# A change to a kernel

A Trainium2 kernel in Tile. Each change is traced through the code before it is run; then its result is given, and at the end why.

## The inputs

From the reference program:

~~~python
D_MODEL = 1024
BATCH = 1
SEQ = 512
DEPTH = 2
DEC_BATCH = 8
DEC_SEQ = 8
PAST_LEN = 2048
PAGE_SIZE = 128
N_META = 16
D_FF = 2816
SSD_HEADS = 8
SSD_HEAD_DIM = 64
SSD_INNER = SSD_HEADS * SSD_HEAD_DIM
SSD_GROUPS = 2
SSD_STATE = 64
SSD_CONV = 4
SSD_CONV_DIM = SSD_INNER + 2 * SSD_GROUPS * SSD_STATE
CHUNK = 128
SB_HEADS = 8
SB_HEAD_DIM = 64
SB_WIDTH = SB_HEADS * SB_HEAD_DIM
BLOCK_Q = 128
D_MIX = SSD_INNER + SB_WIDTH
IN_COLS = SSD_INNER + SSD_CONV_DIM + SSD_HEADS + 3 * SB_WIDTH
EPS = 1e-6
kernel_name = 'hymba_ssd_stickbreaking_macaron_step'
~~~

The reference program's inputs, by name, type and shape:

~~~text
x_prompt: float32 [1, 512, 1024]
x_sample: float32 [8, 8, 1024]
cache_k: float32 [2, 160, 128, 8, 64]
cache_v: float32 [2, 160, 128, 8, 64]
state_ssm: float32 [2, 8, 8, 64, 64]
state_conv: float32 [2, 8, 3, 768]
page_table: int32 [8, 16]
meta_tokens: float32 [16, 1024]
norm_ffn1: float32 [2, 1024]
ffn1_w_gu: float32 [2, 1024, 5632]
ffn1_w_down: float32 [2, 2816, 1024]
norm_mix: float32 [2, 1024]
w_in: float32 [2, 1024, 2824]
conv_w: float32 [2, 4, 768]
conv_b: float32 [2, 768]
dt_bias: float32 [2, 8]
A_log: float32 [2, 8]
D_skip: float32 [2, 8]
ssd_norm: float32 [2, 512]
q_norm: float32 [2, 64]
k_norm: float32 [2, 64]
sb_bias: float32 [2, 8]
sb_out_norm: float32 [2, 512]
w_out: float32 [2, 1024, 1024]
norm_ffn2: float32 [2, 1024]
ffn2_w_gu: float32 [2, 1024, 5632]
ffn2_w_down: float32 [2, 2816, 1024]
~~~

## The kernel

This version passes the check below. Parts that the changes do not touch are left out, as marked.

~~~python
from contextlib import ExitStack, contextmanager, nullcontext
import numpy as np
import concourse.bass as bass
import concourse.tile as tile
from concourse import mybir
F32 = mybir.dt.float32
F32R = mybir.dt.float32r
BF16 = mybir.dt.bfloat16
I32 = mybir.dt.int32
AF = mybir.ActivationFunctionType
ALU = mybir.AluOpType
PSUM = bass.MemoryType.PSUM
DRAM = bass.MemoryType.DRAM
D = 1024
KD = 8
DFF = 2816
NTOK = 592
NPHYS = 160
BIG = -30000.0
FAR = -1e20
CHUNKS = [(0, 16), (16, 128), (144, 128), (272, 128), (400, 128), (528, 64)]
def const_arrays():
    p = np.arange(128)
    f = np.float32
    a32 = np.arange(32)
    c = {}
    c["ident"] = np.eye(128)
    c["ones"] = np.ones((128, 1))
    c["half"] = p[:, None] // 64 == np.arange(32)[None, :]
    o8 = np.zeros((128, 64))
    q64 = np.arange(64)
    same = q64[:, None] // 8 == q64[None, :] // 8
    o8[:64] = same
    c["one8"] = o8
    c["srep"] = p[:, None] % 32 == p[None, :] % 32
    a16 = np.arange(16)[None, :]
    c["sel16"] = (p[:, None] % 8 == a16 % 8) & (p[:, None] // 32 % 2 == a16 // 8)
    c["mko"] = ((p[:, None] // 8) % 4 == np.arange(4)[None, :])
    sm = np.zeros((128, 8))
    sm[:64] = q64[:, None] // 8 == np.arange(8)[None, :]
    c["seqm"] = sm
    dsel = np.zeros((128, 8))
    for h in range(8):
        dsel[h, h] = 1.0
        dsel[32 + h, h] = 1.0
    c["dsel"] = dsel
    c["koff"] = ((p % 8) * 16)[:, None]
    c["voff"] = ((p % 32) * 4)[:, None]
    c["kt16"] = np.broadcast_to(np.arange(16)[None, :], (128, 16))
    return {k: np.ascontiguousarray(v.reshape(128, -1)).astype(f) for k, v in c.items()}
def mask_arrays():
    p = np.arange(128)
    q64 = np.arange(64)
    same = q64[:, None] // 8 == q64[None, :] // 8
    m = {}
    m["id"] = np.eye(128)
    m["ns"] = np.where(p[None, :] < p[:, None], 0.0, FAR)
    m["nd"] = np.where(p[:, None] <= p[None, :], 0.0, BIG)
    r = p[:, None] % 32
    m["n4"] = np.where(np.arange(32)[None, :] < r, 0.0, BIG)
    n8s = np.zeros((128, 64))
    n8d = np.zeros((128, 64))
    n8s[:64] = np.where(same & (q64[None, :] < q64[:, None]), 0.0, BIG)
    n8s[64:] = n8s[:64]
    n8d[:64] = np.where(same & (q64[:, None] <= q64[None, :]), 0.0, BIG)
    m["n8s"] = n8s
    m["n8d"] = n8d
    m["tri"] = p[:, None] <= p[None, :]
    t8 = np.zeros((128, 64))
    t8[:64] = same & (q64[:, None] <= q64[None, :])
    m["tri8"] = t8
    return {k: v.astype(np.float32) for k, v in m.items()}
def pack(d):
    off, o = {}, 0
    for k, v in d.items():
        off[k] = (o, v.shape[1])
        o += v.shape[1]
    return off, np.ascontiguousarray(np.concatenate(list(d.values()), 1))
ORDER = "dts conv k z scan kfin vout P0-8 P8-10 P10-12 mix newk tail kout xload".split()
PRI = {"gemm": 508, "scan": 0, "kfin": 1140, "newk": 2458, "dts": 0, "gemm:k": 0, "gemm:conv": 199, "gemm:wo": 693, "tail": 799, "gemm:z": 1391}
UNIT = {
# ... lines 82 to 88 left out
class Kern:
    def __init__(self, tc, ctx, I, O, CA, CM):
        self.tc, self.nc, self.I, self.O = tc, tc.nc, I, O
        self.CA, self.CM = CA, CM
        pool = lambda name, bufs, **kw: ctx.enter_context(tc.tile_pool(name=name, bufs=bufs, **kw))
        self.cp = pool("cp", 1)
        self.ap = pool("ap", 14)
        self.xp = pool("xp", 1)
        self.hp_ = pool("xh", 16)
        self.wp = pool("wp", 3)
        self.tp = pool("tp", 6)
        self.kv = pool("kv", 2)
        self.sm = pool("sm", 2)
# ... lines 102 to 107 left out
    def cst(self, shape, name, dt=F32):
        return self.cp.tile(shape, dt, name=name)
    def act(self, name, shape=None, dt=F32):
        return self.ap.tile(shape or [128, NTOK], dt, name=name, tag="a")
    def tmp(self, name, shape=None, dt=F32):
        return self.tp.tile(shape or [128, 620], dt, name=name, tag="t")
    XTAGS = ["dec", "dec", "hx", "hx", "e2", "xd", "xe", "yt"]
    def hidden(self, name):
        self.nh = (getattr(self, "nh", 0) + 1) % 16
        if self.nh < 2:
            return self.kv.tile([128, NTOK], F32R, name=name, tag="kn", bufs=6)
        return self.ap.tile([128, NTOK], F32R, name=name, tag="a")
    def ssd(self, name, shape, tag=None):
        tag = tag or name
        return self.xp.tile(shape, F32, name=name, tag=tag, bufs=self.XTAGS.count(tag))
    def xtiles(self):
        self.X = [self.xp.tile([128, NTOK], F32, name=f"x{k}", tag=t, bufs=self.XTAGS.count(t))
                  for k, t in enumerate(self.XTAGS)]
    def half(self, name, dt=F32R, shape=None):
        return self.hp_.tile(shape or [128, NTOK], dt, name=name, tag="xh")
    def small(self, name, shape, dt=F32, bufs=None):
        return self.sm.tile(shape, dt, name=name, tag=name, bufs=bufs)
    WIDE, NARROW, PAST = ("g", "pm", "g", "pm", "g", "sc"), ("g",), ("sc", "pw", "po")
    def bank(self, name, shape=None, cycle=None):
        cycle = cycle or self.cycle
        self.turn += 1
        tag = cycle[self.turn % len(cycle)]
        pool = {"g": self.pg, "pm": self.pm}.get(tag, self.pq)
        return pool.tile(shape or [128, 512], F32, name=name, tag=tag)
    def pair(self, name, cycle=None):
        return [self.bank(f"{name}{h}", None, cycle) for h in range(2)]
    def own(self, tag, shape):
        return self.pq.tile(shape, F32, name=tag, tag=tag)
    def mis(self, shape, name="mis"):
        return self.pm.tile(shape, F32, name=name, tag="pm")
    @contextmanager
    def together(self, after=()):
        self.grp, self.after = [], list(after)
        yield
        g, self.grp = self.grp, None
        sync, order = (mybir.DependencyInfo(c, mybir.DependencyReason.DATA)
# ... lines 149 to 158 left out
        of = lambda i: [a.bass_ap.tensor.name for a in i.ins if getattr(a, "bass_ap", None) is not None]
        own = set(of(first))
        need = [w for t in dict.fromkeys(t for i in g[1:] for t in of(i)) if t not in own for w in self.writers.get(t, [])[-8:]]
        for w in dict.fromkeys(need):
            self.tc.add_manual_dep(first, w, sync, reason="together")
        for i in self.after:
            self.tc.add_manual_dep(first, i.name, order, reason="together")
        for x, y in zip(g, g[1:]):
            self.tc.add_manual_dep(y, x.name, order, reason="together")
    def mm(self, *a, **k):
        if not self.grp:
            i = self.nc.tensor.matmul(*a, **k).ins
        else:
            with self.tc.high_priority(100000):
                i = self.nc.tensor.matmul(*a, **k).ins
        if self.grp is not None:
            self.grp.append(i)
        return i
    def cols(self, c0, n):
        self.c0, self.n = c0, n
        self.c1 = c0 + 2 * n
    def hv(self, t):
        return t[:, self.c0:self.c1].rearrange("p (a n) -> p a n", a=2)
    def each(self, ps, t):
        tv = self.hv(t)
        return [(ps[h][:, 0:self.n], tv[:, h, :]) for h in range(2)]
    def times_r(self, ps, t, P=128):
        tv, rv = self.hv(t), self.hv(self.R)
        for h in range(2):
            self.nc.vector.tensor_tensor(tv[0:P, h, :], ps[h][0:P, 0:self.n], rv[0:P, h, :], ALU.mult)
    def setup(self):
        nc, I = self.nc, self.I
        off, arr = self.CA
        w = arr.shape[1]
        call = self.call = self.cst([128, w], "call")
        nc.sync.dma_start(call[:, 0:129], I["c_const"][:, 0:129])
        for k, (o, n) in off.items():
            setattr(self, "c_" + k, call[:, o:o + n])
        self.ident = self.c_ident
        self.identr = self.cst([128, 128], "identr", F32R)
        nc.vector.tensor_copy(self.identr, self.ident)
        self.flows, self.hold, self.wait_done, self.gn, self.gl, self.gi = [], False, [], "", "", 0
        self.eps = self.cst([128, 1], "eps")
        nc.vector.memset(self.eps, 1e-6)
        self.XH, self.XL = [None] * KD, [None] * KD
        self.cols(0, 296)
        self.par = self.cst([128, 128], "par")
        self.pcol = {}
        self.params(0, ("norm_ffn1", "norm_mix", "norm_ffn2"))
        self.load_x()
        self.norm_end()
    def params(self, r0, names):
        nc, I = self.nc, self.I
        pr = self.tmp("prow")
        r = 0
        for nm in names:
# ... lines 215 to 218 left out
            else:
                src = I[nm].rearrange("l j (k p) -> (l j k) p", p=128) if nm == "conv_w" else \
                    I[nm].rearrange("l (k p) -> (l k) p", p=128)
                n = src.shape[0]
                nc.sync.dma_start(pr[r:r + n, 0:128], src)
            self.pcol[nm] = (r0 + r, n // 2)
# ... lines 225 to 228 left out
    def setup_rest(self):
        nc, I = self.nc, self.I
        w = self.call.shape[1]
        nc.sync.dma_start(self.call[:, 129:w], I["c_const"][:, 129:w])
        self.params(48, ("conv_w", "conv_b", "ssd_norm", "sb_out_norm", "q_norm", "k_norm"))
        off, arr = self.CM
        n = off["tri"][0]
        mall = self.cst([128, n], "mall", BF16)
        self.trir = self.cst([128, 192], "trir", F32R)
        for o, m, dst in ((0, n, mall), (n, 192, self.trir)):
            mt = self.tmp("mt")
            nc.sync.dma_start(mt[:, 0:m], I["c_mask"][:, o:o + m])
            nc.vector.tensor_copy(dst, mt[:, 0:m])
# ... lines 242 to 244 left out
        self.tri = self.trir.bitcast(F32)
        dk = self.tmp("dk")
        nc.sync.dma_start(dk[0:8, 0:2], I["D_skip"].rearrange("l (j h) -> (l j) h", h=2))
        d2 = self.tmp("d2")
        nc.vector.tensor_copy(d2[0:8, 0:128].rearrange("p (h d) -> p h d", h=2),
                              dk[0:8, 0:2].unsqueeze(2).to_broadcast([8, 2, 64]))
        dpt = self.mis([128, 8], "dpt")
        nc.tensor.transpose(dpt, d2[0:8, 0:128], self.ident[0:8, 0:8])
        self.dcol = self.cst([128, 8], "dcol")
        nc.vector.tensor_copy(self.dcol, dpt)
        self.hp = self.cst([128, 48], "hp")
        for i, nm in enumerate(("dt_bias", "A_log", "sb_bias")):
            nc.sync.dma_start(self.hp[:, i * 16:(i + 1) * 16],
                              I[nm].rearrange("l h -> (l h)").partition_broadcast(128))
        self.nA = self.cst([128, 16], "nA")
        nc.scalar.activation(self.nA, self.hp[:, 16:32], AF.Exp)
        nc.vector.tensor_scalar(self.nA, self.nA, -1.0, None, ALU.mult)
        self.nb = self.cst([128, 16], "nb")
        nc.vector.tensor_scalar(self.nb, self.hp[:, 32:48], -1.0, None, ALU.mult)
        self.b8 = self.cst([128, 16], "b8")
        nc.vector.tensor_scalar(self.b8, self.hp[:, 32:48], 8.0, None, ALU.mult)
        self.bq = self.cst([128, 8], "bq")
        for h in range(4):
            v = self.hp[32 * h:32 * h + 32, 32:48].rearrange("p (x h) -> p x h", h=4)[:, :, h]
            nc.vector.tensor_copy(self.bq[32 * h:32 * h + 32, 0:4], v)
            nc.vector.tensor_scalar(self.bq[32 * h:32 * h + 32, 4:8], v, -1.0, None, ALU.mult)
        self.bt4 = self.cst([128, 8], "bt4")
        for m in range(4):
            v = self.hp[32 * m:32 * m + 32, 32:48].rearrange("p (l m h) -> p l m h", l=2, h=2)[:, :, m, :]
            o = self.bt4[32 * m:32 * m + 32, :].rearrange("p (s l h) -> p s l h", s=2, l=2)
            nc.vector.tensor_copy(o[:, 0], v)
            nc.vector.tensor_scalar(o[:, 1], v, -1.0, None, ALU.mult)
        ptk = self.cst([128, 8], "ptk", I32)
        ptv = self.cst([128, 32], "ptv", I32)
        pt = I["page_table"]
        for g in range(16):
            nc.sync.dma_start(ptk[8 * g:8 * g + 8, :], pt[:, g].partition_broadcast(8))
        ptr = pt.rearrange("b (a x) -> x (b a)", x=4)
        for x in range(4):
            nc.sync.dma_start(ptv[32 * x:32 * x + 32, :], ptr[x].partition_broadcast(32))
        kf = self.cst([128, 8], "kf")
        vf = self.cst([128, 32], "vf")
        nc.vector.tensor_copy(kf, ptk)
        nc.vector.tensor_copy(vf, ptv)
        nc.vector.tensor_scalar(kf, kf, 128.0, self.c_koff, ALU.mult, ALU.add)
        nc.vector.tensor_scalar(vf, vf, 128.0, self.c_voff, ALU.mult, ALU.add)
        nc.vector.tensor_scalar(kf, kf, 0.5, None, ALU.mult)
        nc.vector.tensor_scalar(vf, vf, 0.5, None, ALU.mult)
        self.kidx, self.vidx = [], []
        for l in range(2):
            ki = self.cst([128, 8, 8], f"ki{l}", I32)
            nc.vector.scalar_tensor_tensor(ki, kf.unsqueeze(2).to_broadcast([128, 8, 8]), float(l * NPHYS * 64),
                                           self.c_kt16[:, 0:8].unsqueeze(1).to_broadcast([128, 8, 8]),
                                           ALU.add, ALU.add)
            vi = self.cst([128, 32, 2], f"vi{l}", I32)
            nc.vector.scalar_tensor_tensor(vi, vf.unsqueeze(2).to_broadcast([128, 32, 2]), float(l * NPHYS * 64),
                                           self.c_kt16[:, 0:2].unsqueeze(1).to_broadcast([128, 32, 2]),
                                           ALU.add, ALU.add)
            self.kidx.append(ki)
            self.vidx.append(vi)
        self.kflat = I["cache_k"].rearrange("l n (x k) h d -> (l n x) (k h d)", k=2)
        self.vflat = I["cache_v"].rearrange("l n (x k) h d -> (l n x) (k h d)", k=2)
        self.QBD = [self.cst([128, 16, 4, 8], f"qbd{i}") for i in range(1)]
        for t in self.QBD:
            nc.gpsimd.memset(t, 0.0)
        self.Cbd = [self.cst([128, 2, 128], f"cbd{i}") for i in range(1)]
        for t in self.Cbd:
            nc.gpsimd.memset(t, 0.0)
        self.car = [self.cst([128, 128], f"car{i}") for i in range(2)]
        self.tot = [self.cst([128, 128], f"tot{i}") for i in range(2)]
        for t in self.car + self.tot:
            nc.gpsimd.memset(t, 1.0)
        self.dtw = [self.cst([128, 4, 40], f"dtw{h}", F32R) for h in range(2)]
        for t in self.dtw:
            nc.gpsimd.memset(t.bitcast(F32), 0.0)
        self.zero = self.cst([128, 1], "zero")
        nc.gpsimd.memset(self.zero, 0.0)
    def pcl(self, nm, l, k):
        c, per = self.pcol[nm]
        c += l * per + k
        return self.par[:, c:c + 1]
    def load_x(self):
        nc, I = self.nc, self.I
        self.xtiles()
        src = [(I["meta_tokens"], 16, 0)]
        xp = I["x_prompt"][0]
# ... lines 331 to 333 left out
        toks = [(self.kv.tile([128, 1024], F32, name="xt", tag="kn", bufs=6), n, c) for _, n, c in src]
# ... lines 335 to 339 left out
        for k in range(KD):
# ... lines 341 to 346 left out
            if k == 0:
                self.split0 = self.split(self.raw0, 4, 0)
            self.norm_tile(k, "norm_ffn1", 0, nc.gpsimd if k in (1, 3, 5) else nc.vector,
                           None if k % 2 else nc.gpsimd)
    def store_y(self, h):
        nc = self.nc
        for b in range(5):
# ... lines 354 to 358 left out
            dst = self.O["y_prompt"][0, b * 128:(b + 1) * 128, :] if b < 4 else \
                self.O["y_sample"].rearrange("b t d -> (b t) d")
            y = self.tmp("y", [128, 512])
            if b % 2:
                nc.scalar.activation(y[0:n, :], ps[0:n, :], AF.Copy)
# ... lines 364 to 366 left out
    def split_f(self, src, k):
        nc = self.nc
        a, b = self.c0, self.c1
        self.XH[k], self.XL[k] = self.half("mh"), self.half("ml")
        nc.scalar.activation(self.XH[k][:, a:b], src[:, a:b], AF.Copy)
        nc.vector.tensor_tensor(self.XL[k][:, a:b], src[:, a:b], self.XH[k][:, a:b].bitcast(F32), ALU.subtract)
    def norm_tile(self, k, nm, l, eng=None, sqeng=None):
# ... lines 374 to 379 left out
        nc.vector.scalar_tensor_tensor(self.XL[k][:, a:b], x[:, a:b], gain, self.XH[k][:, a:b].bitcast(F32),
                                       ALU.mult, ALU.subtract)
        sq = self.tmp("sq")
        if sqeng:
            sqeng.tensor_tensor(sq[:, a:b], x[:, a:b], x[:, a:b], ALU.mult)
        else:
            nc.scalar.activation(sq[:, a:b], x[:, a:b], AF.Square)
        if k == 0:
            self.acc = sq
        elif k == KD - 1:
            self.sq = sq
        else:
            (eng or nc.vector).tensor_tensor(self.acc[:, a:b], self.acc[:, a:b], sq[:, a:b], ALU.add)
    def groups(self):
        return [self.c0 + 128 * i for i in range(4)] + [self.c1 - 128]
    def sums(self, A, B, x, w, t, sel):
        n = self.c1 - self.c0 - 512
        for p, c, m in ((A, self.c0, 512), (B, self.c0 + 512, n)):
            self.nc.tensor.matmul(p[w * x:w * x + w, 0:m], sel, t[:, c:c + m], start=True, stop=True)
            yield
    def by_token(self, A, B, wait):
        nc = self.nc
        n = self.c1 - self.c0
        s = self.tmp("sums")
        nc.scalar.activation(s[:, 0:512], A, AF.Copy)
        nc.scalar.activation(s[:, 512:n], B[:, 0:n - 512], AF.Copy)
        for _ in range(wait):
            yield
        for i in range(4):
            nc.tensor.transpose(A[:, 128 * i:128 * i + 128], s[:, 128 * i:128 * i + 128], self.ident)
            yield
        nc.tensor.transpose(B, s[:, n - 128:n], self.ident)
        yield
    def tok(self, nm, dt=F32, n=8, bufs=1):
        return self.small(nm, [128, 5, 8], dt, bufs)[:, :, 0:n]
    def gather_sums(self, A, B, n, w):
        nc = self.nc
        v = self.tok("rv", n=n)
        pA, pB = A.rearrange("p (g c) -> p g c", c=128), B.unsqueeze(1)
        for p, o in ((pA, v[:, 0:4]), (pB, v[:, 4:5])):
            if w:
                u = p[:, :, ::w]
                k = 128 // w
                s = self.tok("rs", n=4)[:, 0:p.shape[1]]
                nc.vector.tensor_copy(s[:, :, 0:k], u)
                while k > n:
                    k //= 2
                    d = o if k == n else s[:, :, 0:k]
                    nc.vector.tensor_tensor(d, s[:, :, 0:2 * k:2], s[:, :, 1:2 * k:2], ALU.add)
            else:
                nc.vector.tensor_copy(o.rearrange("p g (m u) -> p g m u", u=2),
                                      p.rearrange("p g (m c) -> p g m c", c=32)[:, :, :, 0:2])
        return v
    def rsqrt(self, v, n, inv):
        nc = self.nc
        y, w, hi, lo = self.tok("ry", n=n), self.tok("rw", n=n), self.tok("rhi", F32R, n), self.tok("rlo", F32R, n)
        nc.vector.tensor_scalar(v, v, inv, 1e-6, ALU.mult, ALU.add)
        nc.vector.tensor_scalar(y.bitcast(I32), v.bitcast(I32), -0.5, float(0x5f3759df), ALU.mult, ALU.add)
        for _ in range(3):
            nc.vector.tensor_tensor(w, y, y, ALU.mult)
            nc.vector.scalar_tensor_tensor(w, w, -0.5, v, ALU.mult, ALU.mult)
            nc.vector.scalar_tensor_tensor(y, w, 1.5, y, ALU.add, ALU.mult)
        nc.vector.tensor_copy(hi, y)
        nc.vector.tensor_tensor(lo, y, hi.bitcast(F32), ALU.subtract)
        return y, (hi, lo, y)
    def spread(self, out, r, i, j, w):
        n = 128 // w
        parts, one = (r[0:2], self.identr) if w == 1 else (r[2:3], self.ident)
        for x, part in enumerate(parts):
            for u in range(w):
                self.mm(out[n * u:n * u + n], part[:, i, j + u:j + u + 1].to_broadcast([128, n]), one,
                        start=(x == 0), stop=(x == len(parts) - 1), skip_group_check=True)
            yield
    def spread_all(self, r, j, w, A, B):
        for i in range(4):
            yield from self.spread(A[:, 128 * i:128 * i + 128], r, i, j, w)
        yield from self.spread(B, r, 4, j, w)
    def both(self, A, B, t):
        a, b = self.c0, self.c1
        return [(A, t[:, a:a + 512]), (B[:, 128 - (b - a - 512):128], t[:, a + 512:b])]
    def factor(self, squares, inv, wait):
        nc = self.nc
        R = self.R = self.cp.tile([128, NTOK], F32, name="R", tag="R")
        rt = self.rt = self.small("rt", [128, 5, 1], bufs=1)
        def flow():
            for _ in range(wait[0]):
                yield
            A, B = self.own("po", [128, 512]), self.own("pw", [128, 128])
            w = 128 // len(squares)
            for x, s in enumerate(squares):
                yield from self.sums(A, B, x, w, s, self.c_ones.to_broadcast([128, w]))
            yield from self.by_token(A, B, wait[1])
            y, r = self.rsqrt(self.gather_sums(A, B, 1, w), 1, inv)
            nc.vector.tensor_copy(rt, y)
            for _ in range(wait[2]):
                yield
            yield from self.spread_all(r, 0, 1, A, B)
            for p, o in self.both(A, B, R):
                nc.scalar.activation(o, p, AF.Copy)
            self.hold = False
        self.hold = True
        self.flows.append(flow())
    def norm_end(self):
        self.factor([self.acc, self.sq], 1.0 / D, (8, 0, 20))
        self.acc = self.sq = None
    def raw(self, src, r0, nk, c0, ncol):
        t = self.wp.tile([128, 4, 256], F32, name="raw", tag="raw", bufs=3)
        self.nc.sync.dma_start(t[:, 0:nk, 0:ncol],
                               src[r0:r0 + nk * 128, c0:c0 + ncol].rearrange("(k p) c -> p k c", p=128))
        return t
    def split(self, t, nk, j):
        nc = self.nc
        hi = self.wp.tile([128, 4, 128], F32R, name="whi", tag="whi", bufs=3)
        lo = self.wp.tile([128, 4, 128], F32R, name="wlo", tag="wlo", bufs=3)
        s = t[:, 0:nk, j * 128:(j + 1) * 128]
        nc.scalar.activation(hi[:, 0:nk], s, AF.Copy)
        nc.vector.tensor_tensor(lo[:, 0:nk], s, hi[:, 0:nk].bitcast(F32), ALU.subtract)
        return hi, lo
    def mm3(self, ps, hi, lo, nk, XH, XL, first, last):
        nc = self.nc
        for h in range(2):
            for k in range(nk):
                for i, (w, x) in enumerate(((hi, XH[k]), (hi, XL[k]), (lo, XH[k]))):
                    nc.tensor.matmul(ps[h][:, 0:self.n], w[:, k, :], self.hv(x)[:, h, :],
                                     start=(first and k == 0 and i == 0),
                                     stop=(last and k == nk - 1 and i == 2))
                    self.step()
    def step(self):
        for f in list(self.flows):
            if next(f, self) is self:
                self.flows.remove(f)
    def drain(self):
        while self.flows:
            self.step()
    def ahead(self, what=None, unit=None):
        if not self.p0:
            return nullcontext()
        now = self.tc.cur_priority - self.p0
        u = UNIT.get(f"{what or self.gn}{unit}") if unit is not None else None
        if u is not None:
            return self.tc.high_priority(now - u)
        if what and unit is not None:
            return nullcontext()
        d = PRI.get(what) if what else PRI.get("gemm:" + self.gn, PRI["gemm"])
        return nullcontext() if d is None else self.tc.high_priority(max(0, now - d))
    def gemm(self, src, r0, nk, c0, XH, XL, done, wide=2):
        kcs = []
        k = 0
        while k < nk:
            n = min(4, nk - k)
            kcs.append((k, n))
# ... lines 531 to 536 left out
        def part(k, n, m, ps):
            if k not in raws:
                raws[k] = self.raw0 or self.raw(src, r0 + k * 128, n, c0, wide * 128)
                self.raw0 = None
            with self.ahead(None, base + m):
                hi, lo = self.split0 or self.split(raws[k], n, m)
                self.split0 = None
            self.mm3(ps, hi, lo, n, XH[k:], XL[k:], k == 0, k + n == nk)
        wait = self.wait_done
        for m in range(wide):
            ps = self.pair("g")
            for k, n in kcs:
                part(k, n, m, ps)
            wait.append((done, m, ps))
            if not self.hold:
                with self.ahead(None, base + m):
                    for f, i, p in wait:
                        f(i, p)
                wait.clear()
    def ffn(self, wgu, wdn, after, between=None):
        nc = self.nc
        a, b = self.c0, self.c1
        R = self.R
        XH, XL = list(self.XH), list(self.XL)
        for j0, nj in ((0, 8), (8, 8), (16, 6)):
            HH, HL, gs = [], [], []
            def gate(m, ps):
                g = self.tmp("gs")
                self.times_r(ps, g)
                nc.scalar.activation(g[:, a:b], g[:, a:b], AF.Silu)
                gs.append(g)
            def up(m, ps):
                u = self.tmp("us")
                self.times_r(ps, u)
                nc.vector.tensor_tensor(u[:, a:b], u[:, a:b], gs.pop(0)[:, a:b], ALU.mult)
                hh, hl = self.hidden("hh"), self.hidden("hl")
                nc.scalar.activation(hh[:, a:b], u[:, a:b], AF.Copy)
                nc.vector.tensor_tensor(hl[:, a:b], u[:, a:b], hh[:, a:b].bitcast(F32), ALU.subtract)
                HH.append(hh)
                HL.append(hl)
# ... lines 577 to 580 left out
            for mp in range(4):
                def down(mi, ps):
                    x = self.X[2 * mp + mi]
                    for p, v in self.each(ps, x):
                        nc.vector.scalar_tensor_tensor(v, p, 0.5, v, ALU.mult, ALU.add)
                    if j0 == 16:
                        after(2 * mp + mi)
# ... lines 588 to 590 left out
    def mixer(self, l):
        nc, I, O = self.nc, self.I, self.O
        win = I["w_in"][l]
        R = self.R
        XH, XL = list(self.XH), list(self.XL)
        spill = self.dr.tile([KD, 128, NTOK], F32, name=f"spill{l}")
# ... lines 597 to 599 left out
        S = {}
# ... lines 601 to 607 left out
        OT = q
        c0 = self.c0, self.n
        c1 = (16, 288) if l == 1 else c0
        def heads_k():
            S["k"] = self.heads(win, 1800, "k")
        def gate():
            self.cols(*c1)
            self.gate_in(win)
            self.cols(*c0)
        def mix():
            self.cols(*c1)
            self.gates()
            self.mix_ssd()
            self.cols(*c0)
        def xload():
            self.xtiles()
            for k in range(KD):
                nc.sync.dma_start(self.X[k], spill[k])
# ... lines 626 to 640 left out
        def odone(m, ps):
            x = self.X[m]
            for p, v in self.each(ps, x):
                nc.vector.tensor_tensor(v, p, v, ALU.add)
        MH, ML = list(self.XH), list(self.XL)
        for mp in range(4):
            self.gemm(wo, 0, 4, mp * 256, MH, ML, lambda m, ps: odone(2 * mp + m, ps))
        nc.vector.tensor_tensor(self.oP, self.oP, self.tn, ALU.mult)
        nc.vector.tensor_tensor(self.oP, self.oP, self.on, ALU.add)
        for m in range(4):
            nc.vector.tensor_copy(OT[m][:, 512:528], self.tail[:, m, :])
# ... lines 652 to 655 left out
        MH, ML = list(self.XH), list(self.XL)
        def last(m, ps):
            t = self.tmp("ot")
            self.times_r(ps, t)
            x = self.X[m]
            a, b = self.c0, self.c1
            nc.vector.tensor_tensor(x[:, a:b], x[:, a:b], t[:, a:b], ALU.add)
            self.norm_tile(m, "norm_ffn2", l, nc.gpsimd)
        for mp in range(4):
            self.gemm(wo, 512, 4, mp * 256, MH[4:], ML[4:], lambda m, ps, mp=mp: last(2 * mp + m, ps))
        self.norm_end()
    def queries(self, win):
        nc, l = self.nc, self.l
        q = []
        g = self.pcl("q_norm", l, 0)
        A, B = self.own("sc", [128, 512]), self.own("pw", [128, 512])
        wait = (0, 16, 20)
        def flow(m, s):
            for _ in range(wait[0]):
                yield
            yield from self.sums(A, B, m, 32, s, self.c_half)
            if m < 3:
                return
            yield from self.by_token(A, B[:, 0:128], wait[1])
            v = self.gather_sums(A, B[:, 0:128], 8, 0)
            rt2 = self.tok("rt2", n=1)
            nc.vector.tensor_tensor(rt2, self.rt, self.rt, ALU.mult)
            nc.vector.tensor_tensor(v, v, rt2.to_broadcast([128, 5, 8]), ALU.mult)
            y, r = self.rsqrt(v, 8, 1.0 / 64)
            self.r8, self.nr8 = (self.small(n, [128, 5, 8], bufs=1) for n in ("r8", "nr8"))
            for _ in range(wait[2]):
                yield
            hb = B.rearrange("p (m t) -> p m t", m=4)
            for i in range(4):
                yield from self.spread(hb[:, i], r, 4, 2 * i, 2)
            nc.vector.tensor_scalar(self.r8, y, 0.125, None, ALU.mult)
            nc.vector.tensor_scalar(self.nr8, y, -0.125, None, ALU.mult)
            self.qs, self.qt = self.small("qs", [128, 4, 64], bufs=1), self.small("qt", [128, 4, 32], bufs=1)
            for i in range(4):
                nc.vector.tensor_tensor(self.qs[:, i], q[i][:, 528:592], hb[:, i, 64:128], ALU.mult)
            qd = self.dr.tile([128, 256], F32, name=f"qd{l}")
            nc.sync.dma_start(qd, self.qs.rearrange("p m t -> p (m t)"))
            self.rep = self.cp.tile([128, 4, 4, 64], F32, name="rep", tag="rep")
            for a in range(4):
                nc.sync.dma_start(self.rep[32 * a:32 * a + 32].rearrange("p b m t -> p b (m t)"),
                                  qd.rearrange("(b p) x -> p b x", p=32))
            for i in range(4):
                nc.vector.tensor_tensor(self.qt[:, i], q[i][:, 496:528], hb[:, i, 32:64], ALU.mult)
        def done(m, ps):
            t, s = self.act("q"), self.tmp("hsq")
            for (p, v), (_, w), h in zip(self.each(ps, t), self.each(ps, s), range(2)):
                nc.scalar.activation(w, p, AF.Square)
                nc.vector.scalar_tensor_tensor(v, p, g, self.hv(self.R)[:, h, :], ALU.mult, ALU.mult)
            q.append(t)
            self.flows.append(flow(len(q) - 1, s))
        for p in range(2):
            self.gemm(win, 0, 8, 1288 + p * 256, self.XH, self.XL, done)
        return q
    def heads(self, win, c0, nm):
        T = []
        def done(m, ps):
            t = self.act(nm)
            self.times_r(ps, t)
            T.append(t)
        for p in range(2):
            self.gemm(win, 0, 8, c0 + p * 256, self.XH, self.XL, done)
        return T
    def head_norm(self, T, gain, cycle):
        nc = self.nc
        A, B = self.bank("ss", None, cycle), self.bank("ss", None, cycle)
        a, b = self.c0, self.c1
        run = lambda g: [None for _ in g]
        for m, t in enumerate(T):
            s = self.tmp("hsq")
            nc.scalar.activation(s[:, a:b], t[:, a:b], AF.Square)
            run(self.sums(A, B, m, 32, s, self.c_half))
        run(self.by_token(A, B[:, 0:128], 0))
        _, r = self.rsqrt(self.gather_sums(A, B[:, 0:128], 8, 0), 8, 1.0 / 64)
        g = self.pcl(gain, self.l, 0)
        B = self.bank("hb", [128, 4, 128], cycle)
        for m in range(4):
            A = self.bank("hb", None, cycle)
# ... lines 738 to 741 left out
    def tok_major(self, tiles, c, n, out):
        nc = self.nc
        ps = self.bank("tm")
        for m in range(4):
            nc.tensor.transpose(ps[0:n, m * 128:(m + 1) * 128], tiles[m][:, c:c + n], self.ident)
        nc.scalar.activation(out[0:n, :], ps[0:n, :], AF.Copy)
    def kv_dst(self, nm, b):
        if b < 5:
            n = 128 if b < 4 else 16
            return self.O[nm + "_prompt"][self.l, 0, b * 128:b * 128 + n].rearrange("t h d -> t (h d)"), b * 128, n
        return self.O[nm + "_sample"][self.l].rearrange("b t h d -> (b t) (h d)"), 528, 64
    def k_out(self, k):
        for b in range(6):
            dst, c, n = self.kv_dst("k", b)
            t = self.tmp("ko", [128, 512])
            self.tok_major(k, c, n, t)
            self.nc.sync.dma_start(dst, t[0:n, :])
    def values(self, win):
        nc, l = self.nc, self.l
        ps = [self.bank("v") for _ in range(5)]
        for kp in range(4):
            t = self.wp.tile([128, 4, 256], F32, name="raw", tag="raw", bufs=3)
            tv = t.rearrange("p a b -> p (a b)").rearrange("p (k c) -> p k c", k=2)
            nc.sync.dma_start(tv, win[kp * 256:kp * 256 + 256, 2312:2824].rearrange("(k p) c -> p k c", p=128))
            for u in range(2):
                k = 2 * kp + u
                hi, lo = self.split(t[:, 2 * u:2 * u + 2].rearrange("p a b -> p (a b)").rearrange("p (x c) -> p x c", c=128), 4, 0)
                for i, (w, x) in enumerate(((hi, self.XH[k]), (hi, self.XL[k]), (lo, self.XH[k]))):
                    for c, t0 in enumerate(self.groups()):
                        nc.tensor.matmul(ps[c], x[:, t0:t0 + 128], w.rearrange("p x c -> p (x c)"), start=(k == 0 and i == 0),
                                         stop=(k == 7 and i == 2))
                        self.step()
        self.vd = self.dr.tile([NTOK, 512], F32, name=f"vd{l}")
        for c in range(5):
            v = self.tmp("vt", [128, 512])
            nc.scalar.activation(v, ps[c], AF.Copy, scale=self.rt[:, c, :])
            if c < 4:
# ... lines 779 to 781 left out
            for b in (c,) if c < 4 else (4, 5):
                dst, t0, n = self.kv_dst("v", b)
                r = t0 - self.groups()[c]
                nc.sync.dma_start(dst, v[r:r + n])
    def v_out(self):
        self.V = []
        for b in range(6):
            _, t0, n = self.kv_dst("v", b)
            t = self.half("vk", F32, [128, 512])
            self.nc.sync.dma_start(t[0:n, :], self.vd[t0:t0 + n])
            self.V.append(t)
    def conv(self, win):
        nc, R, l, I, O = self.nc, self.R, self.l, self.I, self.O
# ... lines 795 to 859 left out
        pt = self.mis([128, 6, 8], "dtt")
        nc.vector.memset(pt, 0.0)
        for c, (t0, L) in enumerate(CHUNKS):
            nc.tensor.matmul(pt[0:L, c, :], df[0:40, t0:t0 + L], self.c_dsel[0:40, :], start=True, stop=True)
        sm = lambda n: self.small(n, [128, 6, 8], bufs=1)
# ... lines 865 to 884 left out
        nc, l, I, O = self.nc, self.l, self.I, self.O
        hT = self.small("hT", [128, 256], bufs=1)
        for c, (t0, L) in enumerate(CHUNKS):
# ... lines 888 to 899 left out
    def chunk(self, c, t0, L, hT):
        nc, l, I, O = self.nc, self.l, self.I, self.O
        XC = self.XC
# ... lines 903 to 1003 left out
        nc, l, I, O = self.nc, self.l, self.I, self.O
# ... lines 1005 to 1039 left out
    def normed(self, tiles, groups, gains, inv, k0):
        nc = self.nc
        a, b, n = self.c0, self.c1, self.n
        ng = len(groups)
        A, B = self.mis([128, 512], "gs"), self.mis([128, 128], "gs")
        run = lambda g: [None for _ in g]
        for m in range(4):
            s = self.tmp("gsq")
            nc.scalar.activation(s[:, a:b], tiles[m][:, a:b], AF.Square)
            run(self.sums(A, B, m, 32, s, self.c_ones.to_broadcast([128, 32])))
        run(self.by_token(A, B, 0))
        _, r = self.rsqrt(self.gather_sums(A, B, ng, 32), ng, inv)
        for g, grp in enumerate(groups):
            A, B = self.mis([128, 512], "gb"), self.mis([128, 128], "gb")
# ... lines 1054 to 1059 left out
    def gate_in(self, win):
        nc = self.nc
        a, b = self.c0, self.c1
        self.zd = self.dr.tile([4, 128, NTOK], F32, name=f"zd{self.l}")
        n = [0]
        def done(m, ps):
            z, s = self.tmp("zi"), self.tmp("zsg")
            self.times_r(ps, z)
            nc.scalar.activation(s[:, a:b], z[:, a:b], AF.Sigmoid)
            nc.vector.tensor_tensor(z[:, a:b], z[:, a:b], s[:, a:b], ALU.mult)
            nc.sync.dma_start(self.zd[n[0]][:, a:b], z[:, a:b])
            n[0] += 1
        for p in range(2):
            self.gemm(win, 0, 8, p * 256, self.XH, self.XL, done)
    def gates(self):
        nc = self.nc
        a, b = self.c0, self.c1
        for m in range(4):
            y = self.XC[m]
            z = self.tmp("z", [128, NTOK])
            nc.sync.dma_start(z[:, a:b], self.zd[m][:, a:b])
            nc.vector.tensor_tensor(y[:, a:b], y[:, a:b], z[:, a:b], ALU.mult)
    def mix_ssd(self):
        self.normed(self.XC, [(0, 1), (2, 3)], lambda m: self.pcl("ssd_norm", self.l, m), 1.0 / 256, 0)
    def mix_sb(self, OT):
        nc = self.nc
        a, b, n = self.c0, self.c1, self.n
        sq = []
        for m, t in enumerate(OT):
            gain = self.pcl("sb_out_norm", self.l, m)
            self.XH[4 + m], self.XL[4 + m] = self.half("mh"), self.half("ml")
            nc.scalar.activation(self.XH[4 + m][:, a:b], t[:, a:b], AF.Copy, scale=gain)
            nc.vector.scalar_tensor_tensor(self.XL[4 + m][:, a:b], t[:, a:b], gain, self.XH[4 + m][:, a:b].bitcast(F32),
                                           ALU.mult, ALU.subtract)
            s = self.tmp("gsq")
            nc.scalar.activation(s[:, a:b], t[:, a:b], AF.Square)
            sq.append(s)
        self.factor(sq, 1.0 / 512, (0, 8, 20))
    def sigmoids(self, be, st, z, bias, nbias):
        nc = self.nc
        nc.scalar.activation(be, z, AF.Sigmoid, scale=0.125, bias=bias)
        nc.scalar.activation(st, z, AF.Sigmoid, scale=-0.125, bias=nbias)
    def stay(self, st, rows, a, b):
        sv = st[0:rows, a + 1:b][:, ::-1]
        self.nc.vector.tensor_tensor_scan(sv, sv, self.zero[0:rows].to_broadcast([rows, b - a - 1]), 1.0, ALU.mult, ALU.add)
    def prompt_attn(self, q, k, OT, i0, i1):
        for i in range(i0, i1):
            with self.ahead("prompt", i):
                rest = self.pair_blocks(q, k, OT, i // 3, ((3,), (2, 0), (1,))[i % 3], i)
            if i > i0:
                with self.ahead("prompt", i - 1):
                    todo()
            todo = rest
        with self.ahead("prompt", i1 - 1):
            todo()
    def pair_blocks(self, q, k, OT, m, blocks, i):
# ... lines 1116 to 1127 left out
                for hp in range(2):
                    r0 = 64 * hp
                    self.mm(z[hp][:, s0:s0 + n], q[m][r0:r0 + 64, 128 * b:128 * b + 128], k[m][r0:r0 + 64, 0:n],
                            start=False, stop=(b == seg[-1][0]), skip_group_check=True)
        be = []
        for hp in range(2):
            e, s = (self.half(x, F32, [128, 512]) for x in ("be", "st"))
            be.append(e)
            c = 8 * l + 2 * m + hp
            for b, s0, n in seg:
                h = 2 * m + hp
                zv = z[hp][:, s0:s0 + n]
                nc.scalar.activation(e[:, s0:s0 + n], zv, AF.Sigmoid, scale=self.r8[:, b, h:h + 1], bias=self.hp[:, 32 + c:33 + c])
                nc.scalar.activation(s[:, s0:s0 + n], zv, AF.Sigmoid, scale=self.nr8[:, b, h:h + 1], bias=self.nb[:, c:c + 1])
                self.stay(s, 128, s0, s0 + n)
            nc.gpsimd.tensor_tensor(e[:, 0:o - 1], e[:, 0:o - 1], s[:, 1:o], ALU.mult)
        def rest():
            wt = []
            for hp in range(2):
                p = new("zt")
                for kb in range(o // 128):
                    nc.tensor.transpose(p[:, kb * 128:(kb + 1) * 128], be[hp][:, kb * 128:(kb + 1) * 128], self.ident)
                w = self.kv.tile([128, 512], F32, name="wp", tag="wp", bufs=2)
                nc.scalar.activation(w[:, 0:o], p[:, 0:o], AF.Copy)
                wt.append(w)
            p = new("zo")
            with self.together():
                for b, s0, n in seg:
                    for kb in range(b + 1):
                        for hp in range(2):
                            h = 2 * m + hp
                            self.mm(p[64 * hp:64 * hp + 64, 128 * b:128 * b + 128], V[kb][:, h * 64:(h + 1) * 64],
                                    wt[hp][:, s0 + kb * 128:s0 + kb * 128 + 128], start=(kb == 0), stop=(kb == b))
            at = slice(blocks[-1], blocks[0] + 1, 2)
            d, s = (x[:, 0:512].rearrange("p (b t) -> p b t", b=4)[:, at] for x in (OT[m], p))
            nc.vector.tensor_copy(d, s)
        return rest
    def prompt_tail(self, q, k):
        nc, l, V = self.nc, self.l, self.V
        self.tail = self.small("tail", [128, 4, 16], bufs=1)
        for hp in range(2):
# ... lines 1169 to 1187 left out
            wt = self.kv.tile([128, 512], F32, name="wp", tag="wp", bufs=2)
# ... lines 1189 to 1203 left out
    def new_keys(self, q, k):
# ... lines 1205 to 1208 left out
        for hp in range(2):
            z = self.bank("zn", [64, 4, 64], ("pm",))
            r0 = 64 * hp
            nc.tensor.matmul(z, self.m_id[r0:r0 + 64, r0:r0 + 64],
                             self.m_n8s[r0:r0 + 64, :].unsqueeze(1).to_broadcast([64, 4, 64]),
                             start=True, stop=False, skip_group_check=True)
            with self.together():
                for m in range(4):
                    self.mm(z[:, m, :], self.qs[r0:r0 + 64, m, :], k[m][r0:r0 + 64, 528:592],
                            start=False, stop=(m == 3), skip_group_check=True)
            nc.vector.tensor_tensor(zv[:, hp], z, bv[:, hp].unsqueeze(2).to_broadcast([64, 4, 64]), ALU.add)
        be = self.act("ben", [64, 8, 64])
        st = self.act("stn", [64, 8, 64])
        nc.scalar.activation(be, zs, AF.Sigmoid, scale=0.125)
        nc.scalar.activation(st, zs, AF.Sigmoid, scale=-0.125)
        for h in range(8):
            sv = st[:, h, 1:64][:, ::-1]
            nc.vector.tensor_tensor_scan(sv, sv, self.zero[0:64].to_broadcast([64, 63]), 1.0, ALU.mult, ALU.add)
        nc.vector.tensor_tensor(be[:, :, 0:63], be[:, :, 0:63], st[:, :, 1:64], ALU.mult)
        tot = self.small("totn", [64, 8], bufs=1)
        nc.vector.tensor_tensor(tot, st[:, :, 0], st[:, :, 1], ALU.mult)
        tb = self.act("tb", [64, 8, 64])
        nc.vector.tensor_copy(tb, tot.unsqueeze(2).to_broadcast([64, 8, 64]))
        pt = self.bank("ptn", [128, 4, 64], ("pm",))
        for m in range(4):
            nc.tensor.matmul(pt[:, m, :], tb[:, 2 * m:2 * m + 2, :].rearrange("p a d -> p (a d)"), self.ident[0:64, 0:64],
                             start=True, stop=True)
        self.tn = self.small("tn", [128, 4, 64], bufs=1)
        self.on = self.small("on", [128, 4, 64], bufs=1)
        nc.scalar.activation(self.tn, pt, AF.Copy)
        pw = self.bank("pwn", [64, 8, 64], ("pm",))
        for h in range(8):
            nc.tensor.transpose(pw[:, h, :], be[:, h, :], self.ident[0:64, 0:64])
        wt = self.kv.tile([128, 512], F32, name="wp", tag="wp", bufs=2)
# ... lines 1243 to 1250 left out
    def past(self):
        self.oP = self.cp.tile([128, 4, 64], F32, name="oP", tag="oP")
# ... lines 1253 to 1263 left out
    def past_scores(self, s):
# ... lines 1265 to 1269 left out
        be = [self.kv.tile([128, 512], F32, name="pbe", tag="pb", bufs=4) for _ in range(2)]
        st = [self.kv.tile([128, 512], F32, name="pst", tag="pb", bufs=4) for _ in range(2)]
        for half in range(2):
            sc = self.own("sc", [128, 2, 256])
            for tb in range(2):
                kns, kts = [], []
                for u in range(2):
                    kn = self.kv.tile([128, 1024], F32, name="kn", tag="kn", bufs=6)
# ... lines 1278 to 1281 left out
                for quad in range(2):
                    kt = self.kv.tile([128, 4, 8, 32], F32, name="kt", tag="kt")
# ... lines 1284 to 1300 left out
    def past_weights(self, s, be, st):
# ... lines 1302 to 1306 left out
        pt = self.own("pw", [128, 2, 128])
# ... lines 1308 to 1317 left out
        for quad in range(2):
# ... lines 1319 to 1324 left out
            wt = self.kv.tile([128, 4, 16, 8], F32, name="wt", tag="wt")
# ... lines 1326 to 1329 left out
    def past_values(self, s, wts):
        nc, l = self.nc, self.l
        po = self.own("po", [128, 512])
        for e in range(2):
            for a2 in range(2):
                vs = []
                for a in (2 * a2, 2 * a2 + 1):
                    v = self.kv.tile([128, 2, 512], F32, name="v", tag="kn", bufs=6)
# ... lines 1338 to 1357 left out
    def run(self):
        I = self.I
# ... lines 1360 to 1370 left out
_INS = ["x_prompt", "x_sample", "cache_k", "cache_v", "state_ssm", "state_conv", "page_table", "meta_tokens",
# ... lines 1372 to 1374 left out
_OUTS = [("y_prompt", (1, 512, 1024)), ("y_sample", (8, 8, 1024)), ("k_prompt", (2, 1, 528, 8, 64)),
# ... lines 1376 to 1378 left out
def build(nc, inputs):
    arrays, I, O = {}, {}, {}
    CA, CM = pack(const_arrays()), pack(mask_arrays())
    given = {k: np.ascontiguousarray(inputs[k]) for k in _INS}
    given["c_const"], given["c_mask"] = CA[1], CM[1]
    for name, a in given.items():
        arrays["in_" + name] = a
        I[name] = nc.dram_tensor("in_" + name, a.shape, mybir.dt.from_np(a.dtype), kind="ExternalInput").ap()
    for name, shape in _OUTS:
        O[name] = nc.dram_tensor("out_" + name, shape, F32, kind="ExternalOutput").ap()
    with tile.TileContext(nc, schedule_with_timeline_sim=True) as tc:
        with ExitStack() as ctx:
            Kern(tc, ctx, I, O, CA, CM).run()
    return arrays
def kernel(**inputs):
    import concourse.bacc as bacc
    from concourse.bass_utils import run_bass_kernel_spmd
    nc = bacc.Bacc("TRN2", target_bir_lowering=False, num_devices=1)
    arrays = build(nc, inputs)
    r = run_bass_kernel_spmd(nc, [arrays], core_ids=[0])
    return tuple(r.results[0]["out_" + name] for name, _ in _OUTS)
~~~

## The check

Each version is built for the chip and then run in the instruction-level simulator with its race detector on. The run must end, and the outputs must be finite and agree with the reference within bounds. A version can fail by a data race, a semaphore race, a deadlock, NaN or inf, wrong values, a read of memory that it has not written, or a refusal by the build. The simulator fills memory that was never written with NaN and refuses most reads of bytes that still belong to an earlier tile. Tile gives a tile its slot at its first write; tiles of one tag take their slots in the order in which the code first writes them, while other ready work may be reordered; a deadlock over slots is found when the kernel is built.

## Change 1, to the kernel above

~~~diff
--- before.py
+++ after.py
@@ -46,6 +46,8 @@
     c["dsel"] = dsel
     c["koff"] = ((p % 8) * 16)[:, None]
     c["voff"] = ((p % 32) * 4)[:, None]
+    c["mg"] = p[:, None] // 8 == a16
+    c["mx"] = p[:, None] // 32 == np.arange(4)[None, :]
     c["kt16"] = np.broadcast_to(np.arange(16)[None, :], (128, 16))
     return {k: np.ascontiguousarray(v.reshape(128, -1)).astype(f) for k, v in c.items()}
 def mask_arrays():
@@ -274,18 +276,21 @@
             o = self.bt4[32 * m:32 * m + 32, :].rearrange("p (s l h) -> p s l h", s=2, l=2)
             nc.vector.tensor_copy(o[:, 0], v)
             nc.vector.tensor_scalar(o[:, 1], v, -1.0, None, ALU.mult)
-        ptk = self.cst([128, 8], "ptk", I32)
-        ptv = self.cst([128, 32], "ptv", I32)
-        pt = I["page_table"]
-        for g in range(16):
-            nc.sync.dma_start(ptk[8 * g:8 * g + 8, :], pt[:, g].partition_broadcast(8))
-        ptr = pt.rearrange("b (a x) -> x (b a)", x=4)
-        for x in range(4):
-            nc.sync.dma_start(ptv[32 * x:32 * x + 32, :], ptr[x].partition_broadcast(32))
+        pti = self.tmp("pti", [128, 128], I32)
+        nc.sync.dma_start(pti, I["page_table"].rearrange("b g -> (b g)").partition_broadcast(128))
+        ptf, sel = self.tmp("ptf", [128, 128]), self.tmp("sel", [128, 128])
+        nc.vector.tensor_copy(ptf, pti)
         kf = self.cst([128, 8], "kf")
         vf = self.cst([128, 32], "vf")
-        nc.vector.tensor_copy(kf, ptk)
-        nc.vector.tensor_copy(vf, ptv)
+        for out, m in ((kf, self.c_mg), (vf, self.c_mx)):
+            n, k = out.shape[1], m.shape[1]
+            sv = sel.rearrange("p (a g) -> p a g", g=k)
+            nc.vector.tensor_tensor(sv, ptf.rearrange("p (a g) -> p a g", g=k),
+                                    m.unsqueeze(1).to_broadcast([128, n, k]), ALU.mult)
+            while k > 1:
+                k //= 2
+                d = out.unsqueeze(2) if k == 1 else sv[:, :, 0:k]
+                nc.vector.tensor_tensor(d, sv[:, :, 0:k], sv[:, :, k:2 * k], ALU.add)
         nc.vector.tensor_scalar(kf, kf, 128.0, self.c_koff, ALU.mult, ALU.add)
         nc.vector.tensor_scalar(vf, vf, 128.0, self.c_voff, ALU.mult, ALU.add)
         nc.vector.tensor_scalar(kf, kf, 0.5, None, ALU.mult)
@@ -397,6 +402,11 @@
         for p, c, m in ((A, self.c0, 512), (B, self.c0 + 512, n)):
             self.nc.tensor.matmul(p[w * x:w * x + w, 0:m], sel, t[:, c:c + m], start=True, stop=True)
             yield
+    def token_sums(self, out, squares, sel):
+        for i, t0 in enumerate(self.groups()):
+            for x, t in enumerate(squares):
+                self.nc.tensor.matmul(out[:, i], t[:, t0:t0 + 128], sel, start=(x == 0), stop=(x == len(squares) - 1))
+                yield
     def by_token(self, A, B, wait):
         nc = self.nc
         n = self.c1 - self.c0
@@ -433,7 +443,8 @@
     def rsqrt(self, v, n, inv):
         nc = self.nc
         y, w, hi, lo = self.tok("ry", n=n), self.tok("rw", n=n), self.tok("rhi", F32R, n), self.tok("rlo", F32R, n)
-        nc.vector.tensor_scalar(v, v, inv, 1e-6, ALU.mult, ALU.add)
+        s, v = v, self.tok("rv", n=n)
+        nc.vector.tensor_scalar(v, s, inv, 1e-6, ALU.mult, ALU.add)
         nc.vector.tensor_scalar(y.bitcast(I32), v.bitcast(I32), -0.5, float(0x5f3759df), ALU.mult, ALU.add)
         for _ in range(3):
             nc.vector.tensor_tensor(w, y, y, ALU.mult)
@@ -465,11 +476,9 @@
             for _ in range(wait[0]):
                 yield
             A, B = self.own("po", [128, 512]), self.own("pw", [128, 128])
-            w = 128 // len(squares)
-            for x, s in enumerate(squares):
-                yield from self.sums(A, B, x, w, s, self.c_ones.to_broadcast([128, w]))
-            yield from self.by_token(A, B, wait[1])
-            y, r = self.rsqrt(self.gather_sums(A, B, 1, w), 1, inv)
+            P = B[:, 0:5].unsqueeze(2)
+            yield from self.token_sums(P, squares, self.c_ones)
+            y, r = self.rsqrt(P, 1, inv)
             nc.vector.tensor_copy(rt, y)
             for _ in range(wait[2]):
                 yield
@@ -673,14 +682,13 @@
         def flow(m, s):
             for _ in range(wait[0]):
                 yield
-            yield from self.sums(A, B, m, 32, s, self.c_half)
+            P = A[:, 0:40].rearrange("p (g h) -> p g h", g=5)
+            yield from self.token_sums(P[:, :, 2 * m:2 * m + 2], [s], self.c_half[:, 0:2])
             if m < 3:
                 return
-            yield from self.by_token(A, B[:, 0:128], wait[1])
-            v = self.gather_sums(A, B[:, 0:128], 8, 0)
-            rt2 = self.tok("rt2", n=1)
+            rt2, v = self.tok("rt2", n=1), self.tok("rq")
             nc.vector.tensor_tensor(rt2, self.rt, self.rt, ALU.mult)
-            nc.vector.tensor_tensor(v, v, rt2.to_broadcast([128, 5, 8]), ALU.mult)
+            nc.vector.tensor_tensor(v, P, rt2.to_broadcast([128, 5, 8]), ALU.mult)
             y, r = self.rsqrt(v, 8, 1.0 / 64)
             self.r8, self.nr8 = (self.small(n, [128, 5, 8], bufs=1) for n in ("r8", "nr8"))
             for _ in range(wait[2]):
@@ -1140,7 +1148,7 @@
                 nc.scalar.activation(e[:, s0:s0 + n], zv, AF.Sigmoid, scale=self.r8[:, b, h:h + 1], bias=self.hp[:, 32 + c:33 + c])
                 nc.scalar.activation(s[:, s0:s0 + n], zv, AF.Sigmoid, scale=self.nr8[:, b, h:h + 1], bias=self.nb[:, c:c + 1])
                 self.stay(s, 128, s0, s0 + n)
-            nc.gpsimd.tensor_tensor(e[:, 0:o - 1], e[:, 0:o - 1], s[:, 1:o], ALU.mult)
+            nc.vector.tensor_tensor(e[:, 0:o - 1], e[:, 0:o - 1], s[:, 1:o], ALU.mult)
         def rest():
             wt = []
             for hp in range(2):
~~~

### Trace

1. The diff, in order.
- `const_arrays`: adds `mg` [128,16] and `mx` [128,4] before `kt16`. Tile `call` grows by 20 fp32 columns, 80 bytes per partition.
- `setup_rest`: `ptk`, `ptv` and their 20 small DMAs give way to `pti`, `ptf`, `sel` (tag "t", 6 slots), one DMA and vector adds into `kf`, `vf`.
- `token_sums`: a new generator of matmuls with one or two output columns.
- `rsqrt`: the scaled value goes into a new tile `self.tok("rv", n=n)`; the argument is only read.
- `factor`: sums go to `P = B[:, 0:5].unsqueeze(2)` in bank "pw"; `A` ("po") is first written in `spread_all`.
- `queries`: sums go to `A[:, 0:40]` in bank "sc"; new tile `rq`.
- `pair_blocks`: one multiply moves from GpSimd to VectorE.

2. Constants. `setup` loads `call[:, 0:129]`, which is `ident` (128) plus `ones` (1). The new columns lie beyond 129, and `setup_rest` loads `call[:, 129:w]` at its start. `c_mg` and `c_mx` get their names from the loop over `off.items()`. The offsets of `kt16` follow from `pack`. Both masks are written before they are read.

3. Page table. Old: `ptk[8g+j, b] = pt[b, g]`, so `kf[p, b] = pt[b, p//8]`. New: flat index b*16+g, viewed as (a=8, g=16), masked by `p//8 == g` and summed over g, gives the same. For partition 17 only g=2 survives. Old `vf[p, 4b+a] = pt[b, 4a + p//32]`. New: b*16+4a+x is (4b+a)*4+x, masked by `p//32 == x`, which matches. The loop for `kf` takes k through 8, 4, 2, 1. At k=8 it adds `sv[:, :, 0:8]` and `sv[:, :, 8:16]` into the first; the output equals the first input element for element and is disjoint from the second. At k=1 `out.unsqueeze(2)` is [128,8,1], the shape of both inputs. The values are small integers, exact in fp32. Three live "t" tiles fit in six slots.

4. `token_sums` in `factor`. `out[:, i]` is [128,1], the stationary operand is `t[:, t0:t0+128]` and the moving operand is `c_ones` [128,1], so each row is one token's sum over partitions. Could a start destroy an earlier group's sum? For i=0, x=0 starts and x=1 adds; then i=1 starts. The Trainium skill's PSUM page states that a first matmul clears the bits of its bank and quadrants but not the data. Group 0 is already complete, so its value stays. `groups()` gives 0, 128, 256, 384, 464 for c1=592, and with c0=16 it gives 16, 144, 272, 400, 464, all inside the written range `a:b`. These are the token groups that the old transposes produced.

5. `token_sums` in `queries`. The out slice is `P[:, :, 2*m:2*m+2]` and the moving operand is `c_half[:, 0:2]`, columns `p//64 == 0` and `== 1`: heads 2m and 2m+1. Each matmul has start and stop both true, since the list holds one tile, so interleaved flows cannot lose a partial sum. Flow 3 is appended last and reads `P` after all ten columns per m are traced. `tensor_tensor(v, P, rt2...)` has one PSUM input and one SBUF input, which is legal for VectorE. `rq` is a name used nowhere else in the printed lines.

6. Length of the held flow. For `norm_end` the old yields are 8+4+5+0+20+10 = 47, so the flow ended at call 48. New: 8+10+20+10 = 48, ending at call 49. A gemm with nk=8 makes 2*8*3 = 48 steps per m, so `hold` is still true at the end of m=0 and `done(0)` is traced after the matmuls of m=1. Can this lock the banks? Four accumulator banks are then wanted. `done(0)` needs only m=0's sums and `R`, and `R` needs only `po`/`pw` matmuls; neither depends on an m=1 matmul, so ready work can free the banks whatever the count. `gemm` is partly left out, but its printed loop empties `wait` in order after m=1. For `mix_sb` the old count is 8+8+5+20+10 = 51 and the new one 20+20+10 = 50; with 24 steps per m both end inside m=2. No cycle follows from these counts.

7. `A` in `factor` and `B` in `queries` are now first written later than the other tile of each pair. Each takes its slot at that later write and is read only afterwards, so each holds its bank for less time.

8. `rsqrt`, through `factor`: `s` is the PSUM view `P` and the new `rv` lies in SBUF. The input and output tiles differ, and the slot of `rv` is released by earlier finished calls. Through `queries`: `s` is the `rq` tile and the new one is `rv`. Both are distinct slots and close.

9. `rsqrt`, through the remaining callers. `normed` has `_, r = self.rsqrt(self.gather_sums(A, B, ng, 32), ng, inv)`, and `head_norm` has `self.rsqrt(self.gather_sums(A, B[:, 0:128], 8, 0), 8, 1.0 / 64)`. `gather_sums` is unchanged and begins with `v = self.tok("rv", n=n)`; its writes take the slot of tag "rv". How many slots has that tag? `def tok(self, nm, dt=F32, n=8, bufs=1)` passes `bufs=1` to `small`, where tag equals name: one slot.

10. Follow the single slot. Call the tile from `gather_sums` rv1, holding the slot. In `rsqrt`, `s, v = v, self.tok("rv", n=n)` makes rv2 of the same tag. The first write of rv2 is `nc.vector.tensor_scalar(v, s, inv, 1e-6, ALU.mult, ALU.add)`, which reads rv1. The slot goes to rv2 only after rv1 is released, and the release depends on every accessor of rv1, this instruction among them. The instruction waits for a slot that only its own completion frees. Could it count as an in-place update? In the old line `tensor_scalar(v, v, ...)` source and destination were one tile; now they are two tiles of one tag. No reordering breaks a wait of an instruction on itself.

11. Is such a call reached? `mix_ssd` calls `self.normed(self.XC, ...)`, and the printed `mix()` in `mixer` calls `self.mix_ssd()`. The call of `mix` is in a left-out part, but "mix" stands in `ORDER` and the SSD half of the output has no other printed normalisation. `head_norm` has the same form, its caller also left out. Lines left out of `normed` cannot alter this; its `rsqrt` line is printed.

12. `pair_blocks`: `e[:, 0:o-1]` times `s[:, 1:o]` on VectorE, in place on `e` only, both SBUF tiles starting at partition 0, so their quadrants agree. Tile orders the scan before the product and the product before the transposes.

13. Weighing. The page table, the new sums, the longer hold and the engine move hold up on the printed lines. The `rv` tag with one slot, read and first written by the same `tensor_scalar` after `gather_sums`, is a cycle on every schedule, and it is met at the build, before any value is computed. The forecast is a slot deadlock found when the kernel is built.

Verdict before the run: it deadlocks (chance of passing: 4 in 100).

### Result

The version deadlocked.

~~~text
DeadlockException: Deadlock detected!
Tile raw_10278 (needed by I-10279, InstDMACopy from kernel.py::496) is waiting for a slot of tag 'raw' (without tag= or offset=, a tile's tag is its name) of pool 'wp' (bufs=3); all of that tag's slots are held by raw_10044, raw_10110, raw_10176.
Tile whi_10078 (needed by I-10080, InstActivation from kernel.py::504) is waiting for a slot of tag 'whi' (without tag= or offset=, a tile's tag is its name) of pool 'wp' (bufs=3); all of that tag's slots are held by whi_10012, whi_10046, whi_9980.
Tile rv_9050 (needed by I-9051, InstTensorScalarPtr from kernel.py::447) is waiting for a slot of tag 'rv' (without tag= or offset=, a tile's tag is its name) of pool 'sm' (bufs=1); all of that tag's slots are held by rv_9043.
Tile rs_9683 (needed by I-9684, InstTensorCopy from kernel.py::434) is waiting for a slot of tag 'rs' (without tag= or offset=, a tile's tag is its name) of pool 'sm' (bufs=1); all of that tag's slots are held by rs_9680.
Tile h0_23574 (needed by I-23575, InstDMACopy from kernel.py::1025) is waiting for a slot of tag 'hx' of pool 'xp' (bufs=2); all of that tag's slots are held by x2_9962, x3_9963.
If the tiles on a line above must be live at the same time, raise bufs= for their tag or give some of them another tag.
  line 1405, in kernel: arrays = build(nc, inputs)
  line 1397, in build: with tile.TileContext(nc, schedule_with_timeline_sim=True) as tc:
~~~

## Trying a fix

Steps 9 and 10 of the trace found this fault. In the message, rv_9050, needed by I-9051 at line 447, is the new tile of `rsqrt`; rv_9043 holds the only 'rv' slot of pool 'sm' (bufs=1). A repair can give source and result different tags.

~~~diff
--- before.py
+++ after.py
@@ -425,5 +425,5 @@
     def gather_sums(self, A, B, n, w):
         nc = self.nc
-        v = self.tok("rv", n=n)
+        v = self.tok("rq", n=n)
         pA, pB = A.rearrange("p (g c) -> p g c", c=128), B.unsqueeze(1)
         for p, o in ((pA, v[:, 0:4]), (pB, v[:, 4:5])):
~~~

`gather_sums` now fills `rq`, and `rsqrt` reads it while first writing `rv`, so the self-wait is gone for `head_norm` and `normed` alike. `queries` already has the tag `rq` in the same shape, so no space is added, and each `rq` tile is last read by the scaling. The other waits in the message plausibly follow from this one. What remains is a fault hidden behind the build stop, such as another bank order, since many lines are left out. Chance of passing: 83 in 100.

The patched version passed the check.

The run confirms the rename: with the gathered sums in `rq`, the build no longer stops and the outputs agree with the reference; the patched version was not run on a chip. It cures the fault and keeps every part of the change. One slot of `rq` now serves `gather_sums` and `queries`, so their uses take turns, as they did on "rv" before the change. The single run tests the hunks of the change together, and proves none alone.

## Why change 1 failed

The rule comes from the code and the message: a tile cannot be read by the first write of another tile of its one-slot tag, because that write waits for a release which depends on itself. The passing kernel was protected because its `rsqrt` scaled `v` in place, within one tile, so the scaling asked for no second slot.

On a chip. The build stops while the instructions are being ordered, so no program exists and nothing reaches a chip.

The trace in hindsight. Steps 9 and 10 decided it, and both hold. The recounted yields stand: 47 before and 48 after in `norm_end`, 51 and 50 in `mix_sb`. Step 11 leaned on left-out callers and dwelt on `normed`. Two copies and four `rsqrt` tiles fit between the numbers of `rv_9043` and `rv_9050`, with no `rs` tile, so the stuck call is likely the one in `head_norm`, which the same step named as equal. The patched version passes with the new page-table sums, `token_sums`, the one-call longer hold of step 6 and the VectorE multiply in place; the trace named no second fault, and the run showed none.

To carry over. When an in-place update is changed to write a fresh tile, check the tag and `bufs` of the source tile at every caller. If both share a one-slot tag, the first write waits for its own read.
